# A change to a kernel

A Trainium2 kernel in Tile. Each change is traced through the code before it is run; then its result is given, and at the end why.

## The inputs

From the reference program:

~~~python
D_MODEL = 1024
BATCH = 1
SEQ = 1024
DEPTH = 1
DEC_BATCH = 1
DEC_SEQ = 2048
PAST_LEN = 128
D_MIX = D_MODEL
D_SSM = D_MIX // 2
D_ATTN = D_MIX - D_SSM
SSM_GROUP = 16
N_SSM_GROUPS = D_SSM // SSM_GROUP
SSM_STATE = 64
HEAD_DIM = 64
N_HEADS = D_ATTN // HEAD_DIM
N_KV_HEADS = 2
GQA_GROUP = N_HEADS // N_KV_HEADS
WINDOW = 128
BLOCK = 128
N_BUCKETS = 32
MAX_DISTANCE = 128
RMS_EPS = 1e-6
NEG_INF = -1e30
STEP_MIN = 0.001
STEP_MAX = 0.1
D_IN_PROJ = 2 * D_SSM + D_ATTN + 2 * N_KV_HEADS * HEAD_DIM + D_ATTN
SPLITS = (D_SSM, 2 * D_SSM, 2 * D_SSM + D_ATTN,
          2 * D_SSM + D_ATTN + N_KV_HEADS * HEAD_DIM,
          2 * D_SSM + D_ATTN + 2 * N_KV_HEADS * HEAD_DIM)
kernel_name = "hymba_s5_window_gqa_encoder"
_first_inputs = setup_inputs
_narrow_inputs = setup_inputs
~~~

The reference program's inputs, by name, type and shape:

~~~text
x_prompt: float32 [1, 1024, 1024]
x_sample: float32 [1, 2048, 1024]
norm_w: float32 [1, 1024]
w_in: float32 [1, 1024, 2304]
lam_re: float32 [1, 2, 32, 64]
lam_im: float32 [1, 2, 32, 64]
log_step: float32 [1, 2, 32]
b_re: float32 [1, 2, 32, 64, 16]
b_im: float32 [1, 2, 32, 64, 16]
c_re: float32 [1, 2, 32, 16, 64]
c_im: float32 [1, 2, 32, 16, 64]
d_skip: float32 [1, 32, 16]
w_glu: float32 [1, 512, 512]
b_glu: float32 [1, 512]
ssm_norm_w: float32 [1, 512]
sink: float32 [1, 8]
attn_norm_w: float32 [1, 512]
w_out: float32 [1, 1024, 1024]
rel_bias: float32 [32, 8]
final_norm_w: float32 [1024]
~~~

## The kernel

This version passes the check below. Parts that the changes do not touch are left out, as marked.

~~~python
import math
from contextlib import ExitStack
import numpy as np
import concourse.bass as bass
import concourse.tile as tile
from concourse import mybir
from concourse._compat import with_exitstack
F32 = mybir.dt.float32
F32R = mybir.dt.float32r
BF16 = mybir.dt.bfloat16
I32 = mybir.dt.int32
AF = mybir.ActivationFunctionType
ALU = mybir.AluOpType
PSUM = bass.MemoryType.PSUM
DRAM = bass.MemoryType.DRAM
P = 128
SEQS = (1024, 2048)
NTOK = sum(SEQS)
DM = 1024
KM = DM // P
HALF = 512
NH = 8
HD = 64
NG = 32
NDG = 64
GH = 16
T = 8
UNIT = 1024
NU = NTOK // UNIT
UC = UNIT // T
CH = 256
NBLK = NTOK // P
EPS = 1e-6
NEG = -1e30
COL_U, COL_Z, COL_Q, COL_V = 0, 512, 1024, 1664
QK = 640
VZ = 640
def f32(t):
    return t.bitcast(F32)
# ... lines 40 to 42 left out
def hymba_layer_kernel(ctx, tc, x, xt, w_in, nw, lre, lim, lstep, bre, bim, cre, cim, dsk, w_glu, bglu,
                       snw, anw, sink, w_out, relb, fnw, ident_d, flip_d, onehot, out):
    nc = tc.nc
    V, A, G, TE = nc.vector, nc.scalar, nc.gpsimd, nc.tensor
    def pool(name, bufs=1, side=None, space=None):
        kw = {"reuse_waits": "tile"}
        if space is DRAM:
            kw = {}
        if space is not None:
            kw["space"] = space
        if side is not None:
            kw["side"] = side
        return tc.tile_pool(name=name, bufs=bufs, **kw)
    def load(dst, src):
        nc.sync.dma_start(out=dst, in_=src)
    def store(dst, src):
# ... lines 59 to 71 stand in the diff
    csc = dp.tile([P, NDG, P], F32, name="csc")
    msc = dp.tile([P, NG, P], F32, name="msc")
    bvsc = dp.tile([NH, 512], F32, name="bvsc")
    ident = cp.tile([P, P], F32, name="ident")
    load(ident, ident_d)
    nw_sb = cp.tile([P, KM], F32, name="nw_sb")
    load(nw_sb, nw)
    nwq_sb = cp.tile([P, KM], F32, name="nwq_sb")
    V.tensor_scalar_mul(nwq_sb, nw_sb, 0.125)
    ones = cp.tile([P, 1], F32, name="ones")
    V.memset(ones, 1.0)
    ssq = cp.tile([P, NBLK], F32, name="ssq")
    rstd = cp.tile([P, NBLK], F32, name="rstd")
    ssq_s = cp.tile([P, NBLK], F32, name="ssq_s")
    rs_s = cp.tile([P, NBLK], F32, name="rs_s")
    sq_s = cp.tile([P, NBLK], F32, name="sq_s")
# ... lines 88 to 92 left out
    nsgn = cp.tile([P, 1], F32, name="nsgn")
    V.memset(nsgn[0:64], 1.0)
    V.memset(nsgn[64:128], -1.0)
    rsp = ctx.enter_context(pool("rsp", bufs=2))
    def rsqrt(eng, dst, src, n, scale, sq=None):
        v = rsp.tile([P, n], F32, tag=f"rv{n}", name="rv")
        eng.tensor_scalar(out=v, in0=src, scalar1=scale, scalar2=EPS, op0=ALU.mult, op1=ALU.add)
        yi = rsp.tile([P, n], I32, tag=f"ry{n}", name="ry")
        eng.tensor_scalar(out=yi, in0=v.bitcast(I32), scalar1=-0.5, scalar2=1597463007.0,
# ... lines 102 to 127 stand in the diff
        TE.matmul(ps, lhsT=wh, rhs=xl, start=False, stop=False)
        TE.matmul(ps, lhsT=wl, rhs=xh, start=False, stop=last)
    def ssm_prep(prep, prep2, pps):
        cnt = [0]
        def sm(n=NDG, dt=F32, p=prep2):
            cnt[0] += 1
            return p.tile([P, n], dt, tag=f"s{cnt[0]}", name=f"s{cnt[0]}")
        def tt(o, a, b, op):
            V.tensor_tensor(out=o, in0=a, in1=b, op=op)
        def ts(o, a, s1, op0, s2=None, op1=None):
            if op1 is None:
# ... lines 139 to 142 left out
        for h in range(2):
            load(lr[64 * h:64 * h + 64], lre)
            load(li[64 * h:64 * h + 64], lim)
        load(dt, lstep.partition_broadcast(P) if len(lstep.shape) == 1 else
             bass.AP(tensor=lstep.tensor, offset=lstep.offset, ap=[[0, P], [1, NDG]]))
        MAGIC = 12582912.0
        def exp_(o, xin):
            xc, n, r, p, h, e1, e2 = sm(), sm(), sm(), sm(), sm(), sm(dt=I32), sm(dt=I32)
            ts(xc, xin, -174.0, ALU.max, 174.0, ALU.min)
            ts(n, xc, 1.4426950408889634, ALU.mult, MAGIC, ALU.add)
# ... lines 153 to 168 left out
        mag, th = sm(), sm()
# ... lines 170 to 178 left out
        for cc in (c1, c2, c3):
# ... lines 180 to 182 left out
        A.activation(out=sn, in_=th, func=AF.Sin)
# ... lines 184 to 186 left out
        A.activation(out=cs, in_=kk, func=AF.Sin)
# ... lines 188 to 193 left out
        nr, den, q1, q2, cr, ci, cis = sm(), sm(), sm(), sm(), sm(), sm(), sm()
# ... lines 195 to 198 left out
        V.reciprocal(out=den, in_=den)
# ... lines 200 to 219 left out
        V.tensor_copy(out=a_r, in_=pr[:, T])
# ... lines 221 to 226 left out
        G.tensor_copy(out=pbr[:, :, bw], in_=pr[:, :, bw])
# ... lines 228 to 256 left out
        NB = 8
        for dg0 in range(0, NDG, NB):
            slot = 1 if dg0 < NG else 0
            st = prep2.tile([P, NB, T, GH], F32, tag="bst", name="bst", bufs=2)
            s2 = prep2.tile([P, NB, T, GH], F32, tag="bst2", name="bst2", bufs=1)
            eng = V if dg0 % (4 * NB) else G
# ... lines 263 to 266 left out
                ps = pps.tile([P, 4, P], F32, tag="pp", name="pstr")
# ... lines 268 to 273 left out
    def ssm_prep_c(prep, prep3, pps, xb, pcr, pci):
# ... lines 275 to 283 left out
        V.tensor_tensor(out=dd, in0=ident[0:GH, 0:GH].unsqueeze(1).to_broadcast([GH, NG, GH]),
                        in1=ds_sb.unsqueeze(2).to_broadcast([GH, NG, GH]), op=ALU.mult)
        NB = 4
        W = T * GH
        for g0 in range(0, NG, NB):
            sts = []
            for d in range(2):
                st = prep3.tile([P, NB, T + 1, GH], F32, tag=f"cst{d}", name=f"cst{d}", bufs=2)
                s2 = prep3.tile([P, NB, T + 1, GH], F32, tag=f"cs2{d}", name=f"cs2{d}", bufs=1)
                eng = V if (g0 // NB) % 2 == 0 or d == 0 else G
                dg0 = d * NG + g0
                bp = lambda t: view(t, dg0, [[1, NB], [NDG, T + 1], [0, GH]])
                bx = lambda t: view(t, dg0 * GH, [[GH, NB], [0, T + 1], [1, GH]])
                eng.tensor_tensor(out=st, in0=bx(c1), in1=bp(pcr), op=ALU.mult)
                eng.tensor_tensor(out=s2, in0=bx(c2), in1=bp(pci), op=ALU.mult)
                eng.tensor_tensor(out=st, in0=st, in1=s2, op=ALU.add)
                o = 1 if d == 0 else 0
                store(csc[:, dg0:dg0 + NB], st[:, :, o:o + T].rearrange("p g t h -> p g (t h)"))
                sts.append(st)
            e = prep3.tile([GH, NB, 15 * GH], F32, tag="e", name="e", bufs=2)
            ps = [pps.tile([P, 4, P], F32, tag="pp", name=f"psk{d}") for d in range(2)]
            for i in range(NB):
                for d in range(2):
                    o = 0 if d == 0 else 1
                    TE.matmul(ps[d][0:GH, i], lhsT=xb[:, d * NG + g0 + i],
                              rhs=sts[d][:, i, o:o + T].rearrange("p t h -> p (t h)"), start=True, stop=True)
            V.tensor_tensor(out=e[:, :, W - GH:W], in0=ps[0][0:GH, :, 0:GH], in1=dd[:, g0:g0 + NB], op=ALU.add)
            V.tensor_tensor(out=e[:, :, W - GH:W], in0=ps[1][0:GH, :, W - GH:W], in1=e[:, :, W - GH:W], op=ALU.add)
            A.copy(out=e[:, :, W:], in_=ps[0][0:GH, :, GH:])
            A.copy(out=e[:, :, 0:W - GH], in_=ps[1][0:GH, :, 0:W - GH])
            for j in range(T):
                store(msc[GH * j:GH * j + GH, g0:g0 + NB], e[:, :, (T - 1 - j) * GH:(T - 1 - j) * GH + W])
# ... lines 316 to 324 stand in the diff
        V.memset(S[:, NG:NDG, nk:nk + 1], 0.0)
        NB = 4
        per = 512 // nk
        n = 0
        for g0 in range(0, NG, NB):
            u = load_u(up, units, g0, NB)
            for d in range(2):
                dg0 = d * NG + g0
# ... lines 333 to 339 stand in the diff
                    if n % 2:
                        V.tensor_copy(out=dst, in_=ps)
                    else:
                        A.copy(out=dst, in_=ps)
                    n += 1
    def scan(tp, S, nk):
        row = nk + 1
        def col(k, p0, p1):
            f = 1 + k
            b = NG * row + nk - 1 - k
            s = S[p0:p1]
            return view(s, f, [[b - f, 2], [row, NG]])
        v2 = lambda t: t.rearrange("p (d g) -> p d g", d=2)
        for k in range(1, nk):
            t1 = tp.tile([P, NDG], F32, tag="t1", name="t1", bufs=2)
            t2 = tp.tile([P, NDG], F32, tag="t2", name="t2", bufs=2)
            V.tensor_tensor(out=v2(t2[0:64]), in0=col(k - 1, 64, 128), in1=v2(a_i[64:128]), op=ALU.mult)
            V.tensor_tensor(out=v2(t2[64:128]), in0=col(k - 1, 0, 64), in1=v2(a_i[0:64]), op=ALU.mult)
            V.tensor_tensor(out=v2(t1), in0=col(k - 1, 0, P), in1=v2(a_r), op=ALU.mult)
            V.tensor_tensor(out=v2(t1), in0=v2(t1), in1=col(k, 0, P), op=ALU.add)
            V.tensor_tensor(out=col(k, 0, P), in0=v2(t1), in1=v2(t2), op=ALU.add)
    def c_map(up, pps, S, units, nk):
        NB = 4
        per = 512 // nk
        for g0 in range(0, NG, NB):
            u = load_u(up, units, g0, NB)
            m = up.tile([P, NB, P], F32, tag="m", name="m", bufs=2)
            load(m, msc[:, g0:g0 + NB])
            c = up.tile([P, 2, NB, P], F32, tag="c", name="c", bufs=2)
# ... lines 369 to 387 stand in the diff
    pps = p1.enter_context(pool("ps1", space=PSUM))
    wh = wp.tile([P, KM, 1024], F32R, name="w1h")
    wl = wp.tile([P, KM, 1024], F32R, name="w1l")
    usts = {}
    def rms_chunk(c):
        for b in (2 * c, 2 * c + 1):
            xr = wp.tile([P, DM], F32, tag="xtok", name="xtok", bufs=2)
            load(xr, x[b * P:(b + 1) * P])
            jk = wp.tile([P, DM], BF16, tag="jk", name="jk", bufs=1)
            A.activation(out=jk, in_=xr, func=AF.Square, accum_out=ssq[:, b:b + 1])
        rsqrt(G, rstd[:, 2 * c:2 * c + 2], ssq[:, 2 * c:2 * c + 2], 2, 1.0 / DM)
        ps = pps.tile([P, CH], F32, tag="pr", name="psr", bufs=1)
        for i in range(2):
            TE.matmul(ps[:, i * P:(i + 1) * P], lhsT=rstd[:, 2 * c + i:2 * c + i + 1].to_broadcast([P, P]),
                      rhs=ident, start=True, stop=True)
        rr = wp.tile([P, CH], F32, tag="rr", name="rr", bufs=2)
# ... lines 404 to 444 stand in the diff
    with pool("bm1", side=right) as up:
# ... lines 446 to 480 stand in the diff
        for ft in range(5):
            ps = pps.tile([P, CH], F32, tag="pj", name="psq", bufs=3)
            f = slice(ft * P, (ft + 1) * P)
            for k in range(KM):
                mm3(ps, qh[:, k, f], ql[:, k, f], hi[:, k], lo[:, k], k == 0, k == KM - 1)
# ... lines 486 to 493 stand in the diff
        for i in range(2):
            b = 2 * c + i
            tk = slice(i * P, (i + 1) * P)
            pv = [pps.tile([P, 320], F32, tag="pv", name="psv", bufs=4) for _ in range(2)]
            for k in range(KM):
                for xx, ww, st, sp_ in ((hi, vh, k == 0, False), (hi, vl, False, False), (lo, vh, False, k == KM - 1)):
                    for n in range(2):
                        TE.matmul(pv[n], lhsT=xx[:, k, tk], rhs=ww[:, k, n * 320:(n + 1) * 320], start=st, stop=sp_)
            vt = wp.tile([P, P], F32, tag="vt", name="vt", bufs=2)
            zt = wp.tile([P, HALF], F32, tag="zat", name="zat", bufs=2)
            rb = rstd[:, b:b + 1]
# ... lines 505 to 511 stand in the diff
    woh = p4c.tile([P, KM, DM], F32R, name="woh")
    wol = p4c.tile([P, KM, DM], F32R, name="wol")
    bias = p4c.tile([P, NH, 384], F32, name="bias")
    fn_sb = p4c.tile([P, DM], F32, name="fn_sb")
    sk = p4c.tile([P, NH], F32, name="sk")
    nsk = p4c.tile([P, NH], F32, name="nsk")
    def p4_consts(tp, pps):
        wsc = tp.tile([P, 8], F32, name="wsc")
        load(wsc[:, 0:4], snw)
        load(wsc[:, 4:8], anw)
        V.tensor_scalar_mul(wsc[:, 0:4], wsc[:, 0:4], 0.5)
        for k in range(KM):
            split_w(woh[:, k], wol[:, k], tp, w_out[k * P:(k + 1) * P], DM, wsc[:, k:k + 1])
        load(fn_sb, bass.AP(tensor=fnw.tensor, offset=fnw.offset, ap=[[0, P], [1, DM]]))
        load(sk, bass.AP(tensor=sink.tensor, offset=sink.offset, ap=[[0, P], [1, NH]]))
        V.tensor_scalar_mul(nsk, sk, -1.0)
        rb = tp.tile([33, NH], F32, name="rb")
        V.memset(rb, NEG)
        load(rb[0:32], relb)
        oh = tp.tile([33, 512], F32, name="oh")
# ... lines 532 to 538 stand in the diff
        store(bvsc, bv)
# ... lines 540 to 546 stand in the diff
        c_map(up, pps, S_s, [1, 2], 2 * UC)
    es_s.close()
    with pool("ps4", space=PSUM, bufs=2) as pps, pool("glu") as gp:
        wgh = gp.tile([P, 4, HALF], F32R, name="wgh")
        wgl = gp.tile([P, 4, HALF], F32R, name="wgl")
        for k in range(4):
            split_w(wgh[:, k], wgl[:, k], gp, w_glu[k * P:(k + 1) * P], HALF, 1.0)
        hb = gp.tile([P, 4], F32, name="hb")
        load(hb, bglu)
        V.tensor_scalar_mul(hb, hb, 0.5)
        with pool("p4ct") as tp:
            p4_consts(tp, pps)
        for un in range(NU):
# ... lines 560 to 566 stand in the diff
                glo = gp.tile([P, 4, 512], F32R, tag="glo", name="glo", bufs=2)
                cs = slice(64 * hf, 64 * hf + 64)
                gv = [gr[ft][:, :, cs].rearrange("p j c -> p c j") for ft in range(4)]
                nat = lambda t: t.rearrange("p (c j) -> p c j", j=T)
                for ft in range(4):
                    A.copy(out=nat(ghi[:, ft]), in_=gv[ft])
                    eng = G if ft % 2 else V
                    eng.tensor_tensor(out=nat(glo[:, ft]), in0=gv[ft], in1=nat(f32(ghi[:, ft])), op=ALU.subtract)
                sqs = []
                for ot in range(4):
                    ps = pps.tile([P, 512], F32, tag="pg", name="psg", bufs=3)
                    f = slice(ot * P, (ot + 1) * P)
                    for k in range(4):
                        mm3(ps, wgh[:, k, f], wgl[:, k, f], ghi[:, k], glo[:, k], k == 0, k == 3)
                    t = gp.tile([P, 512], F32, tag="gt", name="gt_", bufs=2)
                    A.activation(out=t, in_=ps, func=AF.Tanh, bias=hb[:, ot:ot + 1], scale=0.5)
                    V.scalar_tensor_tensor(out=nat(t), in0=nat(t), scalar=1.0, in1=gv[ot], op0=ALU.add, op1=ALU.mult)
                    sq = gp.tile([P, 512], F32, tag="gsq", name="gsq", bufs=5)
                    A.activation(out=sq, in_=t, func=AF.Square)
                    sqs.append(sq)
                    zt = gp.tile([P, 512], F32, tag="gz", name="gz", bufs=2)
                    load(zt, zssc[un][f, hf * 512:(hf + 1) * 512])
                    eng = V if ot % 2 else G
                    eng.tensor_tensor(out=zt, in0=t, in1=zt, op=ALU.mult)
                    store(yssc[un][f, hf * 512:(hf + 1) * 512], zt)
                pq = pps.tile([P, 4], F32, tag="pq", name="psq_", bufs=1)
                for i in range(4):
                    for ot in range(4):
                        TE.matmul(pq[:, i:i + 1], lhsT=sqs[ot][:, i * P:(i + 1) * P], rhs=ones,
                                  start=ot == 0, stop=ot == 3)
                b0 = un * 8 + hf * 4
                V.tensor_copy(out=ssq_s[:, b0:b0 + 4], in_=pq)
# ... lines 599 to 605 stand in the diff
        n = s // P
        for b in range(n):
# ... lines 608 to 613 stand in the diff
        m = (w1 - w0) * P
        tk = slice((s0 + w0) * P, (s0 + w1) * P)
        kt = p4.tile([P, 2, 2, (SB + 2) * P], F32R, tag="kt", name="kt", bufs=2)
# ... lines 617 to 736 stand in the diff
    large = 8 + sum((n >= t).astype(np.int64) for t in (12, 16, 23, 32, 46, 64, 91))
    bucket = np.where(rel > 0, 16, 0) + np.where(n < 8, n, large)
    bucket = np.where(n <= P, bucket, 32)
    return (bucket[None, :] == np.arange(33)[:, None]).astype(np.float32)
def layout(inp):
    a = {k: np.asarray(v) for k, v in inp.items()}
    x = np.concatenate([a["x_prompt"][0], a["x_sample"][0]], axis=0)
    dgp = lambda t: t[0].transpose(2, 0, 1).reshape(64, NDG)
# ... lines 745 to 755 stand in the diff
    import concourse.bacc as _bacc
    from concourse.bass_utils import run_bass_kernel_spmd as _run
    nc = _bacc.Bacc("TRN2", target_bir_lowering=False, num_devices=1)
    arrays, args = {}, []
    for i, a in enumerate(layout(inputs)):
        a = np.ascontiguousarray(a)
        arrays[f"in_{i}_dram"] = a
        args.append(nc.dram_tensor(f"in_{i}_dram", a.shape, mybir.dt.from_np(a.dtype), kind="ExternalInput").ap())
    args.append(nc.dram_tensor("out_0_dram", (NTOK, DM), F32, kind="ExternalOutput").ap())
# ... lines 765 to 769 left out
~~~

## The check

Each version is built for the chip and then run in the instruction-level simulator with its race detector on. The run must end, and the outputs must be finite and agree with the reference within bounds. A version can fail by a data race, a semaphore race, a deadlock, NaN or inf, wrong values, a read of memory that it has not written, or a refusal by the build. The simulator fills memory that was never written with NaN and refuses most reads of bytes that still belong to an earlier tile. Tile gives a tile its slot at its first write; tiles of one tag take their slots in the order in which the code first writes them, while other ready work may be reordered; a deadlock over slots is found when the kernel is built.

## Change 1, to the kernel above

~~~diff
--- before.py
+++ after.py
@@ -59,13 +59,13 @@
         nc.sync.dma_start(out=dst, in_=src)
     cp = ctx.enter_context(pool("const"))
     dp = ctx.enter_context(pool("scratch", space=DRAM))
-    usc = [dp.tile([T, NG, GH, UC], F32, name=f"usc{u}") for u in range(NU)]
-    gsc = [dp.tile([T, NG, GH, UC], F32, name=f"gsc{u}") for u in range(NU)]
+    usc = [dp.tile([T, GH, NG, UC], F32, name=f"usc{u}") for u in range(NU)]
+    gsc = [dp.tile([T, GH, NG, UC], F32, name=f"gsc{u}") for u in range(NU)]
     zssc = [dp.tile([HALF, UNIT], F32, name=f"zssc{u}") for u in range(NU)]
     yssc = [dp.tile([HALF, UNIT], F32, name=f"yssc{u}") for u in range(NU)]
     qkh = dp.tile([QK, NTOK], F32, name="qkh")
     qkl = dp.tile([QK, NTOK], F32, name="qkl")
-    vsc = dp.tile([NTOK, P], F32, name="vsc")
+    vsc = dp.tile([NTOK, 2 * P], F32, name="vsc")
     zasc = dp.tile([NTOK, HALF], F32, name="zasc")
     rrsc = dp.tile([P, NTOK], F32, name="rrsc")
     bsc = dp.tile([P, NDG, P], F32, name="bsc")
@@ -102,26 +102,35 @@
                           op0=ALU.mult, op1=ALU.add)
         y = yi.bitcast(F32)
         b = rsp.tile([P, n], F32, tag=f"rb{n}", name="rb")
-        for it in range(4):
-            eng.tensor_tensor(out=b, in0=y, in1=y, op=ALU.mult)
-            eng.tensor_tensor(out=b, in0=b, in1=v, op=ALU.mult)
+        for it in range(3):
+            if n == 1:
+                eng.tensor_scalar(out=b, in0=y, scalar1=y, scalar2=v, op0=ALU.mult, op1=ALU.mult)
+            else:
+                eng.tensor_tensor(out=b, in0=y, in1=y, op=ALU.mult)
+                eng.tensor_tensor(out=b, in0=b, in1=v, op=ALU.mult)
             eng.tensor_scalar(out=b, in0=b, scalar1=-0.5, scalar2=1.5, op0=ALU.mult, op1=ALU.add)
-            d = dst if it == 3 else y
+            d = dst if it == 2 else y
             eng.tensor_tensor(out=d, in0=y, in1=b, op=ALU.mult)
         if sq is not None:
             eng.tensor_tensor(out=sq, in0=dst, in1=v, op=ALU.mult)
-    def split_w(hi, lo, wr, src, n, scale):
-        raw = wr.tile([P, n], F32, tag="wraw", name="wraw")
+    def split_w(hi, lo, wr, src, n, scale, bufs=3):
+        raw = wr.tile([P, n], F32, tag="wraw", name="wraw", bufs=bufs)
         load(raw, src)
         A.activation(out=hi, in_=raw, func=AF.Copy, scale=scale)
         V.scalar_tensor_tensor(out=lo, in0=raw, scalar=scale, in1=f32(hi), op0=ALU.mult, op1=ALU.subtract)
-    def load_x(xp, c, raw_bufs):
-        raw = xp.tile([P, KM, CH], F32, tag="xraw", name="xraw", bufs=raw_bufs)
-        load(raw, xt[:, c * CH:(c + 1) * CH].rearrange("(k p) t -> p k t", p=P))
+    def load_x(xp, c, parts=1, mid=None):
+        raw = xp.tile([P, KM, CH], F32, tag="xraw", name="xraw", bufs=1)
         hi = xp.tile([P, KM, CH], F32R, tag="xhi", name="xhi", bufs=2)
         lo = xp.tile([P, KM, CH], F32R, tag="xlo", name="xlo", bufs=2)
-        A.activation(out=hi, in_=raw, func=AF.Copy)
-        G.tensor_tensor(out=lo, in0=raw, in1=f32(hi), op=ALU.subtract)
+        n = KM // parts
+        for i in range(parts):
+            s = slice(i * n, (i + 1) * n)
+            if mid is not None:
+                mid(i)
+            load(raw[:, s], xt[:, c * CH:(c + 1) * CH].rearrange("(k p) t -> p k t", p=P)[:, s])
+            A.activation(out=hi[:, s], in_=raw[:, s], func=AF.Copy)
+            eng = V if parts > 1 and i % 2 == 0 else G
+            eng.tensor_tensor(out=lo[:, s], in0=raw[:, s], in1=f32(hi[:, s]), op=ALU.subtract)
         return hi, lo
     def mm3(ps, wh, wl, xh, xl, first, last):
         TE.matmul(ps, lhsT=wh, rhs=xh, start=first, stop=False)
@@ -316,9 +325,7 @@
     def load_u(up, units, g0, ng):
         u = up.tile([P, ng, len(units) * UC], F32, tag="ug", name="ug", bufs=2)
         for n, un in enumerate(units):
-            for j in range(T):
-                load(u[GH * j:GH * j + GH, :, n * UC:(n + 1) * UC],
-                     usc[un][j, g0:g0 + ng].rearrange("g h c -> h g c"))
+            load(u[:, :, n * UC:(n + 1) * UC], usc[un][:, :, g0:g0 + ng].rearrange("j h g c -> (j h) g c"))
         return u
     def b_map(up, pps, S, units, nk):
         V.memset(S[:, 0:NG, 0:1], 0.0)
@@ -333,7 +340,7 @@
                 bm = up.tile([P, NB, P], F32, tag="bm", name="bm", bufs=3)
                 load(bm, bsc[:, dg0:dg0 + NB])
                 for i0 in range(0, NB, per):
-                    ps = pps.tile([P, per, nk], F32, tag="pm", name="psb")
+                    ps = pps.tile([P, per, nk], F32, tag="pm", name="psb", bufs=2)
                     for i in range(per):
                         TE.matmul(ps[:, i], lhsT=bm[:, i0 + i], rhs=u[:, i0 + i], start=True, stop=True)
                     dst = S[:, dg0 + i0:dg0 + i0 + per, 1 - d:1 - d + nk]
@@ -369,19 +376,18 @@
             for d in range(2):
                 load(c[:, d], csc[:, d * NG + g0:d * NG + g0 + NB])
             for i0 in range(0, NB, per):
-                ps = pps.tile([P, per, nk], F32, tag="pm", name="psc")
+                ps = pps.tile([P, per, nk], F32, tag="pm", name="psc", bufs=2)
                 for i in range(per):
                     gi = i0 + i
                     TE.matmul(ps[:, i], lhsT=m[:, gi], rhs=u[:, gi], start=True, stop=False)
                     TE.matmul(ps[:, i], lhsT=c[:, 0, gi], rhs=S[:, g0 + gi, 0:nk], start=False, stop=False)
                     TE.matmul(ps[:, i], lhsT=c[:, 1, gi], rhs=S[:, NG + g0 + gi, 1:1 + nk],
                               start=False, stop=True)
-                yt = up.tile([P, per, nk], F32, tag="yt", name="yt", bufs=3)
+                yt = up.tile([P, per, nk], F32, tag="yt", name="yt", bufs=2)
                 A.activation(out=yt, in_=ps, func=AF.Gelu_apprx_tanh)
                 for n, un in enumerate(units):
-                    for j in range(T):
-                        store(gsc[un][j, g0 + i0:g0 + i0 + per].rearrange("g h c -> h g c"),
-                              yt[GH * j:GH * j + GH, :, n * UC:(n + 1) * UC])
+                    store(gsc[un][:, :, g0 + i0:g0 + i0 + per].rearrange("j h g c -> (j h) g c"),
+                          yt[:, :, n * UC:(n + 1) * UC])
     right = "right"
     p1 = ExitStack()
     wp = p1.enter_context(pool("w1"))
@@ -404,41 +410,60 @@
         A.copy(out=rr, in_=ps)
         store(rrsc[:, c * CH:(c + 1) * CH], rr)
         return rr
+    def w1_half(h, k):
+        s = slice(h * 512, (h + 1) * 512)
+        split_w(wh[:, k, s], wl[:, k, s], wp, w_in[k * P:(k + 1) * P, COL_U + h * 512:COL_U + (h + 1) * 512],
+                512, nw_sb[:, k:k + 1], bufs=4)
     def p1_chunk(c):
         un, cc = divmod(c, UNIT // CH)
-        hi, lo = load_x(wp, c, 1)
+        if c == 0:
+            hi, lo = load_x(wp, c, parts=4, mid=lambda i: (w1_half(0, 2 * i), w1_half(0, 2 * i + 1)))
+        else:
+            hi, lo = load_x(wp, c)
         rr = rms_chunk(c)
+        if c == 0:
+            for k in range(KM):
+                w1_half(1, k)
         nc_ = CH // T
+        pss = {}
+        def proj(ft, k):
+            if k == 0:
+                pss[ft] = pps.tile([P, CH], F32, tag="pj", name="psj", bufs=4)
+            f = slice(ft * P, (ft + 1) * P)
+            mm3(pss[ft], wh[:, k, f], wl[:, k, f], hi[:, k], lo[:, k], k == 0, k == KM - 1)
+        if c == 0:
+            for k in range(KM):
+                for ft in range(4):
+                    proj(ft, k)
         for ft in range(8):
-            ps = pps.tile([P, CH], F32, tag="pj", name="psj", bufs=3)
-            for k in range(KM):
-                f = slice(ft * P, (ft + 1) * P)
-                mm3(ps, wh[:, k, f], wl[:, k, f], hi[:, k], lo[:, k], k == 0, k == KM - 1)
-            if ft < 4:
-                if cc == 0:
-                    usts[ft] = wp.tile([P, T, UC], F32, tag="ust", name=f"ust{ft}", bufs=4)
-                perm = lambda t: t.rearrange("p (c j) -> p c j", j=T)
-                V.tensor_tensor(out=usts[ft][:, :, cc * nc_:(cc + 1) * nc_].rearrange("p j c -> p c j"),
-                                in0=perm(ps), in1=perm(rr), op=ALU.mult)
-                if cc == UNIT // CH - 1:
-                    store(usc[un][:, 8 * ft:8 * ft + 8].rearrange("j g h c -> (g h) j c"), usts[ft])
-            else:
-                zt = wp.tile([P, CH], F32, tag="zt", name="zt", bufs=2)
-                V.tensor_tensor(out=zt, in0=ps, in1=rr, op=ALU.mult)
-                A.activation(out=zt, in_=zt, func=AF.Silu)
-                store(zssc[un][(ft - 4) * P:(ft - 3) * P, cc * CH:(cc + 1) * CH], zt)
-    for h in range(2):
-        for k in range(KM):
-            s = slice(h * 512, (h + 1) * 512)
-            split_w(wh[:, k, s], wl[:, k, s], wp, w_in[k * P:(k + 1) * P, COL_U + h * 512:COL_U + (h + 1) * 512],
-                    512, nw_sb[:, k:k + 1])
+            if c or ft >= 4:
+                for k in range(KM):
+                    proj(ft, k)
+            ps = pss[ft]
+            with tc.high_priority():
+                p1_evac(ft, c, un, cc, nc_, ps, rr)
+    def p1_evac(ft, c, un, cc, nc_, ps, rr):
+        if ft < 4:
+            if cc == 0:
+                usts[ft] = wp.tile([P, T, UC], F32, tag="ust", name=f"ust{ft}", bufs=4)
+            perm = lambda t: t.rearrange("p (c j) -> p c j", j=T)
+            V.tensor_tensor(out=usts[ft][:, :, cc * nc_:(cc + 1) * nc_].rearrange("p j c -> p c j"),
+                            in0=perm(ps), in1=perm(rr), op=ALU.mult)
+            if cc == UNIT // CH - 1:
+                store(usc[un][:, 4 * ft:4 * ft + 4].rearrange("j h g c -> (h g) j c"), usts[ft])
+        else:
+            zt = wp.tile([P, CH], F32, tag="zt", name="zt", bufs=2)
+            V.tensor_tensor(out=zt, in0=ps, in1=rr, op=ALU.mult)
+            A.activation(out=zt, in_=zt, func=AF.Silu)
+            store(zssc[un][(ft - 4) * P:(ft - 3) * P, cc * CH:(cc + 1) * CH], zt)
+    SPLIT = 4
+    for c in range(SPLIT):
+        p1_chunk(c)
     with pool("prep", side=right) as prep:
         with pool("prep2", side=right) as prep2:
             r = ssm_prep(prep, prep2, pps)
         with pool("prep3", side=right) as prep3:
             ssm_prep_c(prep, prep3, pps, *r)
-        for c in range(4):
-            p1_chunk(c)
     sp_es = ExitStack()
     spp = sp_es.enter_context(pool("sprompt", side=right))
     S_p = spp.tile([P, NDG, UC + 1], F32, name="S_p")
@@ -446,35 +471,38 @@
         b_map(up, pps, S_p, [0], UC)
     scp = sp_es.enter_context(pool("scan1", side=right))
     scan(scp, S_p, UC)
-    for c in range(4, 12):
+    for c in range(SPLIT, 12):
         p1_chunk(c)
     p1.close()
     es_s = ExitStack()
     ssp = es_s.enter_context(pool("ssample"))
     S_s = ssp.tile([P, NDG, 2 * UC + 1], F32, name="S_s")
-    with pool("ps15", space=PSUM, bufs=4) as pps, pool("m15") as up:
-        c_map(up, pps, S_p, [0], UC)
+    p2 = ExitStack()
+    ww = p2.enter_context(pool("w2w"))
+    qh = ww.tile([P, KM, QK], F32R, name="w2qh")
+    ql = ww.tile([P, KM, QK], F32R, name="w2ql")
+    vh = ww.tile([P, KM, VZ], F32R, name="w2vh")
+    vl = ww.tile([P, KM, VZ], F32R, name="w2vl")
+    with pool("ps15", space=PSUM, bufs=4) as pps:
+        with pool("m15") as up:
+            b_map(up, pps, S_s, [1, 2], 2 * UC)
+        for k in range(KM):
+            r_ = w_in[k * P:(k + 1) * P]
+            split_w(qh[:, k, 0:512], ql[:, k, 0:512], ww, r_[:, COL_Q:COL_Q + 512], 512, nwq_sb[:, k:k + 1], bufs=2)
+            split_w(qh[:, k, 512:640], ql[:, k, 512:640], ww, r_[:, COL_Q + 512:COL_Q + 640], 128, nw_sb[:, k:k + 1], bufs=2)
+        scan(ww, S_s, 2 * UC)
+        for k in range(KM):
+            r_ = w_in[k * P:(k + 1) * P]
+            for s0 in (0, 320):
+                split_w(vh[:, k, s0:s0 + 320], vl[:, k, s0:s0 + 320], ww, r_[:, COL_V + s0:COL_V + s0 + 320], 320,
+                        nw_sb[:, k:k + 1], bufs=2)
+        with pool("m16") as up:
+            c_map(up, pps, S_p, [0], UC)
         sp_es.close()
-        b_map(up, pps, S_s, [1, 2], 2 * UC)
-    p2 = ExitStack()
     wp = p2.enter_context(pool("w2"))
     pps = p2.enter_context(pool("ps2", space=PSUM))
-    scan(wp, S_s, 2 * UC)
-    qh = wp.tile([P, KM, QK], F32R, name="w2qh")
-    ql = wp.tile([P, KM, QK], F32R, name="w2ql")
-    vh = wp.tile([P, KM, VZ], F32R, name="w2vh")
-    vl = wp.tile([P, KM, VZ], F32R, name="w2vl")
-    for k in range(KM):
-        r_ = w_in[k * P:(k + 1) * P]
-        split_w(qh[:, k, 0:512], ql[:, k, 0:512], wp, r_[:, COL_Q:COL_Q + 512], 512, nwq_sb[:, k:k + 1])
-        split_w(qh[:, k, 512:640], ql[:, k, 512:640], wp, r_[:, COL_Q + 512:COL_Q + 640], 128, nw_sb[:, k:k + 1])
-    for k in range(KM):
-        r_ = w_in[k * P:(k + 1) * P]
-        for s0 in (0, 320):
-            split_w(vh[:, k, s0:s0 + 320], vl[:, k, s0:s0 + 320], wp, r_[:, COL_V + s0:COL_V + s0 + 320], 320,
-                    nw_sb[:, k:k + 1])
     for c in range(12):
-        hi, lo = load_x(wp, c, 1)
+        hi, lo = load_x(wp, c)
         rr = wp.tile([P, CH], F32, tag="rr", name="rr2", bufs=2)
         load(rr, rrsc[:, c * CH:(c + 1) * CH])
         tok = slice(c * CH, (c + 1) * CH)
@@ -486,8 +514,9 @@
             t = wp.tile([P, CH], F32, tag="qt", name="qt", bufs=2)
             th = wp.tile([P, CH], F32R, tag="qth", name="qth", bufs=2)
             tl = wp.tile([P, CH], F32R, tag="qtl", name="qtl", bufs=2)
-            V.tensor_tensor(out=t, in0=ps, in1=rr, op=ALU.mult)
-            A.copy(out=th, in_=t)
+            with tc.high_priority():
+                V.tensor_tensor(out=t, in0=ps, in1=rr, op=ALU.mult)
+                A.copy(out=th, in_=t)
             G.tensor_tensor(out=tl, in0=t, in1=f32(th), op=ALU.subtract)
             store(qkh[f, tok], f32(th))
             store(qkl[f, tok], f32(tl))
@@ -505,7 +534,11 @@
             A.activation(out=vt, in_=pv[0][:, 0:128], func=AF.Copy, scale=rb)
             A.activation(out=zt[:, 0:192], in_=pv[0][:, 128:320], func=AF.Silu, scale=rb)
             A.activation(out=zt[:, 192:512], in_=pv[1], func=AF.Silu, scale=rb)
-            store(vsc[b * P:(b + 1) * P], vt)
+            vt2 = wp.tile([P, 2, 2, HD], F32R, tag="vt2", name="vt2", bufs=2)
+            v3 = vt.rearrange("p (k d) -> p k d", k=2)
+            A.copy(out=vt2[:, :, 0], in_=v3)
+            G.tensor_tensor(out=vt2[:, :, 1], in0=v3, in1=f32(vt2[:, :, 0]), op=ALU.subtract)
+            store(vsc[b * P:(b + 1) * P], f32(vt2).rearrange("p k l d -> p (k l d)"))
             store(zasc[b * P:(b + 1) * P], zt)
     p2.close()
     p4c = ctx.enter_context(pool("p4c", side=right))
@@ -532,7 +565,7 @@
         load(oh, onehot)
         fl = tp.tile([P, P], F32, name="fl")
         load(fl, flip_d)
-        ps = pps.tile([P, 512], F32, tag="pm", name="psbv")
+        ps = pps.tile([P, 512], F32, tag="pm", name="psbv", bufs=2)
         TE.matmul(ps[0:NH], lhsT=rb, rhs=oh, start=True, stop=True)
         bv = tp.tile([NH, 512], F32, name="bv")
         V.tensor_copy(out=bv, in_=ps[0:NH])
@@ -540,7 +573,7 @@
         bf = tp.tile([P, NH, 384], F32, name="bf")
         load(bf, bass.AP(tensor=bvsc.tensor, offset=bvsc.offset, ap=[[1, P], [512, NH], [1, 384]]))
         for h in range(NH):
-            ps = pps.tile([P, 512], F32, tag="pm", name="psbf")
+            ps = pps.tile([P, 512], F32, tag="pm", name="psbf", bufs=2)
             TE.matmul(ps[:, 0:384], lhsT=fl, rhs=bf[:, h], start=True, stop=True)
             V.tensor_copy(out=bias[:, h], in_=ps[:, 0:384])
     with pool("ps3", space=PSUM, bufs=2) as pps, pool("m3") as up:
@@ -560,7 +593,7 @@
             gr = []
             for ft in range(4):
                 gt = gp.tile([P, T, UC], F32, tag="gr", name="gr", bufs=5)
-                load(gt, gsc[un][:, 8 * ft:8 * ft + 8].rearrange("j g h c -> (g h) j c"))
+                load(gt, gsc[un][:, 4 * ft:4 * ft + 4].rearrange("j h g c -> (h g) j c"))
                 gr.append(gt)
             for hf in range(2):
                 ghi = gp.tile([P, 4, 512], F32R, tag="ghi", name="ghi", bufs=2)
@@ -599,7 +632,7 @@
         rsqrt(V, rs_s, ssq_s, NBLK, 0.25 / HALF, sq=sq_s)
     p4 = ctx.enter_context(pool("p4"))
     pps = ctx.enter_context(pool("ps5", space=PSUM))
-    SB = 4
+    SB = 2
     blocks = []
     t0 = 0
     for s in SEQS:
@@ -608,6 +641,7 @@
             blocks.append((t0 // P + b, t0 // P, n, b))
         t0 += s
     kw = {}
+    st = {}
     def load_kv(sb, s0, n, b):
         w0 = max(b - 1, 0)
         w1 = min(b + SB + 1, n)
@@ -617,120 +651,211 @@
         for d in range(2):
             for hl, sc in ((0, qkh), (1, qkl)):
                 load(f32(kt[64 * d:64 * d + 64, :, hl, 0:m]), sc[512:640, tk].rearrange("(k d) t -> d k t", k=2))
-        vt = p4.tile([P, SB + 2, P], F32, tag="vt4", name="vt4", bufs=2)
-        load(vt[:, 0:w1 - w0], vsc[tk].rearrange("(b p) f -> p b f", p=P))
+        vt = p4.tile([P, SB + 2, 2 * P], F32R, tag="vt4", name="vt4", bufs=2)
+        load(f32(vt[:, 0:w1 - w0]), vsc[tk].rearrange("(b p) f -> p b f", p=P))
         kw[sb] = (kt, vt, w0)
-    st = {}
-    def stage_a(i):
+    def a_load(i):
         bg, s0, n, b = blocks[i]
         if b % SB == 0:
             load_kv(bg // SB, s0, n, b)
-        if i % 2 == 0:
-            qt = p4.tile([P, NH, 2 * P], F32R, tag="qt4", name="qt4", bufs=2)
-            tk = slice(bg * P, (bg + 2) * P)
-            for hl, sc in ((0, qkh), (1, qkl)):
-                load(f32(qt[64 * hl:64 * hl + 64]), sc[0:512, tk].rearrange("(h d) t -> d h t", d=HD))
-            st["q"] = qt
-        qt = st["q"]
+        qt = p4.tile([P, NH, P], F32R, tag="qt4", name="qt4", bufs=2)
+        tk = slice(bg * P, (bg + 1) * P)
+        for hl, sc in ((0, qkh), (1, qkl)):
+            load(f32(qt[64 * hl:64 * hl + 64]), sc[0:512, tk].rearrange("(h d) t -> d h t", d=HD))
         kt, vt, w0 = kw[bg // SB]
         k0 = max(b - 1, 0)
         k1 = min(b + 2, n)
-        nk = (k1 - k0) * P
-        bo = (k0 - b + 1) * P
-        ko = (k0 - w0) * P
-        q_ = slice((i % 2) * P, (i % 2) * P + P)
-        mx = p4.tile([P, NH], F32, tag="mx", name="mx", bufs=2)
-        sc = []
-        for h in range(NH):
-            kv = h // 4
-            ps = pps.tile([P, 384], F32, tag="sc", name="pssc", bufs=2)
-            TE.matmul(ps[:, 0:nk], lhsT=qt[:, h, q_], rhs=kt[:, kv, 0, ko:ko + nk], start=True, stop=False)
-            TE.matmul(ps[:, 0:nk], lhsT=qt[:, h, q_], rhs=kt[:, kv, 1, ko:ko + nk], start=False, stop=True)
-            s_ = p4.tile([P, 384], F32, tag="s", name="s", bufs=10)
-            V.tensor_tensor_reduce(out=s_[:, 0:nk], in0=ps[:, 0:nk], in1=bias[:, h, bo:bo + nk],
-                                   op0=ALU.add, op1=ALU.max, scale=1.0, scalar=NEG, accum_out=mx[:, h:h + 1])
-            sc.append(s_)
-        nm = p4.tile([P, NH], F32, tag="nm", name="nm", bufs=2)
-        V.scalar_tensor_tensor(out=nm, in0=mx, scalar=-1.0, in1=nsk, op0=ALU.mult, op1=ALU.min)
-        se = p4.tile([P, NH], F32, tag="se", name="se", bufs=2)
-        V.tensor_tensor(out=se, in0=sk, in1=nm, op=ALU.add)
-        den = p4.tile([P, NH], F32, tag="den", name="den", bufs=2)
-        A.activation(out=se, in_=se, func=AF.Exp)
-        for h in range(NH):
-            A.activation(out=sc[h][:, 0:nk], in_=sc[h][:, 0:nk], func=AF.Exp, bias=nm[:, h:h + 1],
-                         accum_out=den[:, h:h + 1])
-        V.tensor_tensor(out=den, in0=den, in1=se, op=ALU.add)
-        V.reciprocal(out=den, in_=den)
-        st[i] = (sc, den, vt, (k0 - w0), (k1 - k0))
-    def stage_b(i):
-        bg = blocks[i][0]
-        sc, den, vt, kb0, nkb = st.pop(i)
-        za = p4.tile([P, HALF], F32, tag="za", name="za", bufs=2)
-        load(za, zasc[bg * P:(bg + 1) * P])
-        po = pps.tile([P, NH, HD], F32, tag="po", name="po", bufs=1)
-        for h in range(NH):
-            pt = pps.tile([P, 3, P], F32, tag="pt", name="pt", bufs=2)
-            for j in range(nkb):
-                TE.transpose(pt[:, j], sc[h][:, j * P:(j + 1) * P], ident)
-            pT = p4.tile([P, 3, P], F32, tag="pT", name="pT", bufs=4)
-            if h % 8 in (1, 4, 6):
-                V.tensor_copy(out=pT[:, 0:nkb], in_=pt[:, 0:nkb])
-            else:
-                A.copy(out=pT[:, 0:nkb], in_=pt[:, 0:nkb])
-            kv = h // 4
-            for j in range(nkb):
-                TE.matmul(po[:, h], lhsT=pT[:, j], rhs=vt[:, kb0 + j, kv * HD:(kv + 1) * HD],
-                          start=j == 0, stop=j == nkb - 1)
+        st[i] = dict(qt=qt, kt=kt, vt=vt, ko=(k0 - w0) * P, bo=(k0 - b + 1) * P, nk=(k1 - k0) * P,
+                     kb0=k0 - w0, nkb=k1 - k0, sc=[None] * NH, bg=bg)
+        for nm in ("mx", "nm", "se", "den"):
+            st[i][nm] = p4.tile([P, NH], F32, tag=nm, name=nm, bufs=3)
+    def a_qk(i, h):
+        d = st[i]
+        nk, ko, bo = d["nk"], d["ko"], d["bo"]
+        ps = pps.tile([P, 384], F32, tag="sc", name="pssc", bufs=2)
+        for hl in range(2):
+            TE.matmul(ps[:, 0:nk], lhsT=d["qt"][:, h], rhs=d["kt"][:, h // 4, hl, ko:ko + nk],
+                      start=hl == 0, stop=hl == 1)
+        s_ = p4.tile([P, 384], F32, tag="s", name="s", bufs=12)
+        V.tensor_tensor_reduce(out=s_[:, 0:nk], in0=ps[:, 0:nk], in1=bias[:, h, bo:bo + nk],
+                               op0=ALU.add, op1=ALU.max, scale=1.0, scalar=NEG, accum_out=d["mx"][:, h:h + 1])
+        d["sc"][h] = s_
+    def a_nm(i, kv):
+        d = st[i]
+        hs = slice(4 * kv, 4 * kv + 4)
+        V.scalar_tensor_tensor(out=d["nm"][:, hs], in0=d["mx"][:, hs], scalar=-1.0, in1=nsk[:, hs],
+                               op0=ALU.mult, op1=ALU.min)
+        V.tensor_tensor(out=d["se"][:, hs], in0=sk[:, hs], in1=d["nm"][:, hs], op=ALU.add)
+    def a_exp(i, h):
+        d = st[i]
+        s_ = d["sc"][h][:, 0:d["nk"]]
+        A.activation(out=s_, in_=s_, func=AF.Exp, bias=d["nm"][:, h:h + 1], accum_out=d["den"][:, h:h + 1])
+        if h % 4 == 3:
+            hs = slice(h - 3, h + 1)
+            A.activation(out=d["se"][:, hs], in_=d["se"][:, hs], func=AF.Exp)
+    def a_den(i, kv):
+        d = st[i]
+        hs = slice(4 * kv, 4 * kv + 4)
+        V.tensor_tensor(out=d["den"][:, hs], in0=d["den"][:, hs], in1=d["se"][:, hs], op=ALU.add)
+        V.reciprocal(out=d["den"][:, hs], in_=d["den"][:, hs])
+    def b_tr(i, h):
+        d = st[i]
+        n = d["nkb"]
+        if h % 4 == 0:
+            for nm in ("ph", "pl"):
+                t = p4.tile([P, 12 * P], F32R, tag=nm, name=nm, bufs=2)
+                d[nm, h // 4] = t[:, 0:4 * n * P].rearrange("p (h j q) -> p h j q", h=4, j=n)
+        pt = pps.tile([P, 3, P], F32, tag="pt", name="pt", bufs=2)
+        for j in range(n):
+            TE.transpose(pt[:, j], d["sc"][h][:, j * P:(j + 1) * P], ident)
+        ph, pl = d["ph", h // 4][:, h % 4], d["pl", h // 4][:, h % 4]
+        A.copy(out=ph, in_=pt[:, 0:n])
+        V.tensor_tensor(out=pl, in0=pt[:, 0:n], in1=f32(ph), op=ALU.subtract)
+    def b_pv(i, kv):
+        d = st[i]
+        n = d["nkb"]
+        pv = pps.tile([P, 4, P], F32, tag="pv", name="pv", bufs=1)
+        for j in range(n):
+            for nm in ("ph", "pl"):
+                TE.matmul(pv, lhsT=d["vt"][:, d["kb0"] + j, kv * P:(kv + 1) * P], rhs=d[nm, kv][:, :, j],
+                          start=j == 0 and nm == "ph", stop=j == n - 1 and nm == "pl")
+        vl_ = p4.tile([HD, 4, P], F32, tag="vlo", name="vlo", bufs=2)
+        A.copy(out=vl_, in_=pv[64:128])
+        V.tensor_tensor(out=vl_, in0=pv[0:64], in1=vl_, op=ALU.add)
+        d["ot"] = vl_
+    def b_out(i, kv):
+        d = st[i]
+        if kv == 0:
+            d["tm"] = pps.tile([P, 512], F32, tag="tm", name="tm", bufs=1)
+        for h in range(4):
+            hh = 4 * kv + h
+            TE.transpose(d["tm"][:, hh * HD:(hh + 1) * HD], d["ot"][:, h], ident[0:64, 0:64])
+    def b_fin(i):
+        d = st[i]
+        bg = d["bg"]
         at = p4.tile([P, HALF], F32, tag="at", name="at", bufs=2)
-        V.tensor_tensor(out=at.rearrange("p (h d) -> p h d", h=NH), in0=po,
-                        in1=den.unsqueeze(2).to_broadcast([P, NH, HD]), op=ALU.mult)
+        V.tensor_tensor(out=at.rearrange("p (h d) -> p h d", h=NH),
+                        in0=d["tm"].rearrange("p (h d) -> p h d", h=NH),
+                        in1=d["den"].unsqueeze(2).to_broadcast([P, NH, HD]), op=ALU.mult)
         jk = p4.tile([P, DM], BF16, tag="jk4", name="jk4", bufs=1)
         ra = p4.tile([P, 1], F32, tag="ra", name="ra", bufs=2)
         A.activation(out=jk[:, 0:HALF], in_=at, func=AF.Square, accum_out=ra)
         rsqrt(G, ra, ra, 1, 1.0 / HALF)
         G.tensor_tensor(out=ra, in0=ra, in1=sq_s[:, bg:bg + 1], op=ALU.mult)
-        V.scalar_tensor_tensor(out=at, in0=at, scalar=ra[:, 0:1], in1=za, op0=ALU.mult, op1=ALU.mult)
-        st["b", i] = at
-    def stage_c(i):
-        bg = blocks[i][0]
-        un, bu = divmod(bg, 8)
-        at = st.pop(("b", i))
+        d["at"], d["ra"] = at, ra
+    def b_gate(i):
+        d = st[i]
+        V.scalar_tensor_tensor(out=d["at"], in0=d["at"], scalar=d["ra"][:, 0:1], in1=d["za"],
+                               op0=ALU.mult, op1=ALU.mult)
+    def c_load(i):
+        d = st[i]
+        un, bu = divmod(d["bg"], 8)
         yt = p4.tile([P, 4, P], F32, tag="ys4", name="ys4", bufs=2)
         load(yt, yssc[un][:, bu * P:(bu + 1) * P].rearrange("(k p) t -> p k t", p=P))
-        xr = p4.tile([P, DM], F32, tag="x4", name="x4", bufs=2)
-        load(xr, x[bg * P:(bg + 1) * P])
+        za = p4.tile([P, HALF], F32, tag="za", name="za", bufs=2)
+        load(za, zasc[d["bg"] * P:(d["bg"] + 1) * P])
+        d.update(za=za, yt=yt)
+    def c_load_x(i):
+        d = st[i]
+        d["x"] = p4.tile([P, DM], F32, tag="x4", name="x4", bufs=3)
+        load(d["x"], x[d["bg"] * P:(d["bg"] + 1) * P])
+    def c_ssm(i):
+        d = st[i]
+        yt = d["yt"]
         mh = p4.tile([P, 8, P], F32R, tag="mh", name="mh", bufs=2)
         ml = p4.tile([P, 8, P], F32R, tag="ml", name="ml", bufs=2)
         A.copy(out=mh[:, 0:4], in_=yt)
         G.tensor_tensor(out=ml[:, 0:4], in0=yt, in1=f32(mh[:, 0:4]), op=ALU.subtract)
-        pm = pps.tile([P, 4, P], F32, tag="pm5", name="pm5", bufs=1)
+        d.update(mh=mh, ml=ml)
+    def c_mix(i):
+        d = st[i]
+        mh, ml = d["mh"], d["ml"]
+        pm = pps.tile([P, 4, P], F32, tag="pv", name="pm5", bufs=1)
         for k in range(4):
-            TE.transpose(pm[:, k], at[:, k * P:(k + 1) * P], ident)
+            TE.transpose(pm[:, k], d["at"][:, k * P:(k + 1) * P], ident)
         A.copy(out=mh[:, 4:8], in_=pm)
         V.tensor_tensor(out=ml[:, 4:8], in0=pm, in1=f32(mh[:, 4:8]), op=ALU.subtract)
-        o = p4.tile([P, DM], F32, tag="o", name="o", bufs=2)
-        pn = [pps.tile([P, 512], F32, tag="pn", name="pn", bufs=2) for _ in range(2)]
-        for k in range(8):
-            for xx, ww, s_, e_ in ((mh, woh, k == 0, False), (mh, wol, False, False), (ml, woh, False, k == 7)):
-                for n in range(2):
-                    TE.matmul(pn[n], lhsT=xx[:, k], rhs=ww[:, k, n * 512:(n + 1) * 512], start=s_, stop=e_)
-        for n in range(2):
-            f = slice(n * 512, (n + 1) * 512)
-            V.scalar_tensor_tensor(out=o[:, f], in0=pn[n], scalar=rs_s[:, bg:bg + 1], in1=xr[:, f],
-                                   op0=ALU.mult, op1=ALU.add)
+    def c_mm(i, n, k):
+        d = st[i]
+        if k == 0:
+            d["pn", n] = pps.tile([P, 512], F32, tag="pn", name="pn", bufs=2)
+        f = slice(n * 512, (n + 1) * 512)
+        mm3(d["pn", n], d["mh"][:, k], d["ml"][:, k], woh[:, k, f], wol[:, k, f], k == 0, k == KM - 1)
+    def c_res(i, n):
+        d = st[i]
+        f = slice(n * 512, (n + 1) * 512)
+        V.scalar_tensor_tensor(out=d["x"][:, f], in0=d["pn", n], scalar=rs_s[:, d["bg"]:d["bg"] + 1],
+                               in1=d["x"][:, f], op0=ALU.mult, op1=ALU.add)
+    def c_fin1(i):
+        d = st[i]
         jk = p4.tile([P, DM], BF16, tag="jk4", name="jk4", bufs=1)
         rf = p4.tile([P, 1], F32, tag="rf", name="rf", bufs=2)
-        A.activation(out=jk, in_=o, func=AF.Square, accum_out=rf)
+        A.activation(out=jk, in_=d["x"], func=AF.Square, accum_out=rf)
         rsqrt(G, rf, rf, 1, 1.0 / DM)
-        V.scalar_tensor_tensor(out=o, in0=o, scalar=rf[:, 0:1], in1=fn_sb, op0=ALU.mult, op1=ALU.mult)
+        d["rf"] = rf
+    def c_fin2(i):
+        d = st.pop(i)
+        o, bg = d["x"], d["bg"]
+        V.scalar_tensor_tensor(out=o, in0=o, scalar=d["rf"][:, 0:1], in1=fn_sb, op0=ALU.mult, op1=ALU.mult)
         store(out[bg * P:(bg + 1) * P], o)
-    for i in range(NBLK + 2):
-        if i < NBLK:
-            stage_a(i)
-        if 1 <= i <= NBLK:
-            stage_b(i - 1)
-        if i >= 2:
-            stage_c(i - 2)
+    def ok(i):
+        return 0 <= i < NBLK
+    def attn_slot(p, h):
+        ia, ib, it, ic, io = p, p - 1, p - 2, p - 3, p - 4
+        if ok(ia):
+            a_qk(ia, h)
+        if ok(it) and h == 0:
+            b_pv(it, 1)
+        if ok(ib):
+            b_tr(ib, h)
+        if h >= 4 and ok(ia):
+            a_exp(ia, h - 4)
+        if h < 4 and ok(ib):
+            a_exp(ib, h + 4)
+        if ok(ic):
+            for j in range(2):
+                c_mm(ic, h // 4, (h % 4) * 2 + j)
+        if h == 0 and ok(io):
+            c_res(io, 1)
+        if h == 4 and ok(ic):
+            c_res(ic, 0)
+        if h == 0 and ok(ib):
+            a_den(ib, 0)
+        if h == 4 and ok(ib):
+            a_den(ib, 1)
+            b_pv(ib, 0)
+        if h == 1:
+            if ok(it):
+                b_out(it, 1)
+            if ok(io):
+                c_fin1(io)
+        if h == 2 and ok(it):
+            b_fin(it)
+            c_ssm(it)
+        if h == 3 and ok(ia):
+            a_nm(ia, 0)
+        if h == 4 and ok(ia + 1):
+            a_load(ia + 1)
+        if h == 5:
+            if ok(ib):
+                b_out(ib, 0)
+            if ok(it):
+                b_gate(it)
+                c_load_x(it)
+            if ok(io):
+                c_fin2(io)
+        if h == 6:
+            if ok(it):
+                c_mix(it)
+            if ok(ib):
+                c_load(ib)
+        if h == 7 and ok(ia):
+            a_nm(ia, 1)
+    with tc.manual_schedule():
+        a_load(0)
+        for p in range(NBLK + 5):
+            for h in range(NH):
+                attn_slot(p, h)
 def t5_onehot():
     rel = np.arange(512) - 255
     n = np.abs(rel)
@@ -745,11 +870,14 @@
     cols = lambda t: t.reshape(-1, P).T
     b4 = lambda t: t[0].transpose(2, 0, 1, 3).reshape(64, NDG, GH)
     c4 = lambda t: t[0].transpose(3, 0, 1, 2).reshape(64, NDG, GH)
+    ssm = np.arange(HALF).reshape(NG, GH).T.ravel()
+    w_in = a["w_in"][0][:, np.concatenate([ssm, HALF + ssm, np.arange(2 * HALF, COL_V + VZ)])]
+    w_out = a["w_out"][0][np.concatenate([ssm, np.arange(HALF, DM)])]
     return [
-        x, x.T, a["w_in"][0], cols(a["norm_w"]), dgp(a["lam_re"]), dgp(a["lam_im"]),
+        x, x.T, w_in, cols(a["norm_w"]), dgp(a["lam_re"]), dgp(a["lam_im"]),
         a["log_step"].reshape(1, NDG), b4(a["b_re"]), b4(a["b_im"]), c4(a["c_re"]), c4(a["c_im"]),
-        a["d_skip"][0].T, a["w_glu"][0], cols(a["b_glu"]), cols(a["ssm_norm_w"]), cols(a["attn_norm_w"]),
-        a["sink"].reshape(1, NH), a["w_out"][0], a["rel_bias"], a["final_norm_w"].reshape(1, DM),
+        a["d_skip"][0].T, a["w_glu"][0][ssm][:, ssm], cols(a["b_glu"][0][ssm]), cols(a["ssm_norm_w"][0][ssm]), cols(a["attn_norm_w"]),
+        a["sink"].reshape(1, NH), w_out, a["rel_bias"], a["final_norm_w"].reshape(1, DM),
         np.eye(P, dtype=np.float32), np.ascontiguousarray(np.eye(P, dtype=np.float32)[::-1]), t5_onehot(),
     ]
 def kernel(**inputs):
~~~

### Trace

**Step 1. Hunks, in order.**
- Scratch: `usc`/`gsc` become `[T, GH, NG, UC]`; `vsc` widens to 256 columns.
- `rsqrt`: three iterations, with pointer scalars when n is 1.
- `split_w`: bufs 3, 4 or 2. `load_x`: optional parts.
- `load_u` and the `c_map` store: one DMA per unit. `pm` bufs 2, `yt` bufs 2.
- Phase 1: `pj` bufs 4, chunk 0 k-outer, `p1_evac`, four chunks before prep.
- Phase 2: pool `ww`, `m15`/`m16`, reordered maps, `vt2`.
- Attention: rewritten as slots under `manual_schedule`, SB 2.
- `layout`: SSM channels permuted.

**Step 2. Permutation.** `ssm = np.arange(HALF).reshape(NG, GH).T.ravel()` makes new channel h*32+g the old g*16+h. Tile ft=1 holds channels 128..255, which are h 4..7 with all g. It is stored to `usc[un][:, 4:8]` as `(h g) j c`, the same order. `load_u` merges `(j h)`: the j stride is 16 times the h stride, so the merge is legal, and partition 16j+h matches the old `GH * j` blocks. The `gsc` store and the `gr` load mirror this. z columns, both sides of `w_glu`, `b_glu`, the norm weight and the `w_out` rows all take `ssm`. The column tail ends at 1664+640 = 2304, equal to D_IN_PROJ. Numbers agree.

**Step 3. rsqrt.** Is three rounds enough? Starting error near 3.4e-2 goes to about 2e-3, 5e-6, then below fp32 rounding. With n=1, (y*y)*v equals the old pair. Is a whole tile accepted as a scalar? `bvsc.tensor` and `bvsc.offset` show that tiles carry an access pattern's fields, and `v` is [P,1] fp32, as is `y`. Both scalars share a dtype, as the Trainium skill's VectorE page asks for that engine. On G all operands are in SBUF. No fault found.

**Step 4. Phase 1 PSUM and order.** Banks: pr 1 + pj 4 + pp 1 + pm 2 = 8, exactly the eight banks. Chunk 0 opens `pss[0..3]` at k=0, four tiles in four slots; each is evacuated before ft=4 needs one. `w1_half(0, ·)` runs in `mid` before `proj` reads `wh[:, k, 0:512]`; `w1_half(1, k)` precedes ft 4..7. `p1_evac` is defined before the first `p1_chunk` call. The `pp` pair on one slot is cleared by reordering: `psk0` takes its four matmuls and two readers without needing `psk1`, then frees the slot.

**Step 5. SBUF totals.** Phase 2 peak:
- `S_s` 65,792
- `ww` 4*20,480 + `wraw` 4,096 + t1/t2 1,024 = 87,040
- `w2`: xraw 8,192; xhi and xlo 32,768; rr 2,048; the q trio 6,144; vt 1,024; zat 4,096; vt2 2,048 = 56,320
- constants: ident 512, small tiles about 600, `a_r`/`a_i` 512; rsp 960; about 2,600

The sum is near 211,750 against about 208 KiB. It fits by about 1.2 KB; lines 88 to 92 are left out and could shift it slightly.

At `m16`: 65,792 + S_p 33,024 + scan1 1,024 + 87,040 + 20,480 + 2,600 = 209,960; fits. With `p4ct`: p4c 81,984 + glu 94,240 + 29,248 + 2,600 = 208,072; fits. Attention: p4 123,392 + 81,984 + 2,600 = 207,976; fits. Phase 1: `w1` is about 142 KiB, and with S_p and bm1 about 188 KiB. Prep itself is partly left out; `w1` grew by 6 KiB.

**Step 6. Phase 2 order.** `b_map` for S_s, then `scan(ww, S_s)`, then `c_map` for S_p before `sp_es.close()`. S_p was scanned in phase 1. `qh` and `vh` are written before the chunk loop. ps15 closes before ps2 opens (pj 3 + pv 4 = 7). `vt2` is [k, l, d] and is stored flat, so columns kv*128..+127 hold 64 hi then 64 lo.

**Step 7. Attention dataflow by slot.** Block i:
- Slots (i,0..7): `a_qk`; `a_nm(0)` at h=3, after heads 0..3; `a_nm(1)` at h=7.
- `a_exp` heads 0..3 at (i,4..7), heads 4..7 at (i+1,0..3).
- `b_tr(h)` at (i+1,h): head 0 reads an exp from (i,4), head 4 one from (i+1,0). All earlier.
- `a_den(0)` at (i+1,0), after the `se` exp at (i,7); `a_den(1)` at (i+1,4), after (i+1,3).
- `b_pv(0)` at (i+1,4), `b_out(0)` at h=5; `b_pv(1)` at (i+2,0), `b_out(1)` at h=1; `b_fin` at (i+2,2).
- `za` loaded at (i+1,6), `b_gate` at (i+2,5), `c_mix` at (i+2,6); `c_mm` across (i+3,0..7); `c_res(0)` at (i+3,4), `c_res(1)` at (i+4,0); fin1 h=1, fin2 h=5.

The last block 23 finishes at p=27; the loop reaches 28. Every dictionary entry is set before use.

**Step 8. Can the fixed order deadlock on slots?** Banks: sc 2, pt 2, pv 1, tm 1, pn 2 = 8.
- `s`: at (p,h) at most 9 live, 12 slots.
- `ph`/`pl`: kv0 is last read at (i+1,4), kv1 at (i+2,0), which stands before `b_tr(ib, 0)`; two suffice.
- `pn`: at (p,0) n=0 is opened while n=1 of the prior block awaits `c_res(io, 1)`; two slots.
- `tm`: freed at h=2, reopened at h=5.
- `vt4`: the tile of group sb-2 is last read at (2sb-1,0) and its slot is rewritten at (2sb-1,4).
- `x4`: p-4, p-3, p-2 live; the store of p-5 was issued at (p-1,5).
- `qt4`, `mh`, `den`: released at least one slot earlier.

No wait points forward in the order.

**Step 9. Operand rules.** `pv` takes 512 fp32 columns, one bank; the group starts at j=0 with `ph` and stops at the last `pl`. `A.copy(out=vl_, in_=pv[64:128])` shifts 64 partitions, then V adds `pv[0:64]` to SBUF: one PSUM input, as the Trainium skill's PSUM page requires. Rows 0..63 carry v_hi and rows 64..127 v_lo, so the sum is the full product. Transposes into `tm` use a 64x64 identity on 64 partitions. G never touches PSUM here. With n=2, `ph` is viewed as 4*2*128 columns and only written columns are read. SB=2 gives at most four blocks, the size of `kt`; both sequences have even block counts, so no group straddles them.

**Step 10. Weighing.** No certain fault appears. The riskiest access is the fixed-order reuse of `vt4`, closed by `b_pv(it, 1)` at h==0 standing before `a_load(ia + 1)` at h==4. What remains is the phase 2 space margin near 1.2 KB and unseen allocator detail, which would be a build refusal. Forecast: it should pass.

Verdict before the run: it passes the check (chance of passing: 81 in 100).

### Result

The version passed the check.

## Why change 1 passed

A near version read memory that it had not written, or went out of bounds:

~~~text
RuntimeError: Attempt to read data for sbuf tensor ph_12072 (id: 1721) accessed memory that's potentially conflicting with
  - glo_11687 (line 600, id: 1664)
  - ghi_11802 (line 599, id: 1677)
~~~

From that version to this one:

~~~diff
--- before.py
+++ after.py
@@ -705,9 +705,9 @@
             for nm in ("ph", "pl"):
                 t = p4.tile([P, 12 * P], F32R, tag=nm, name=nm, bufs=2)
-                d[nm] = t[:, 0:4 * n * P].rearrange("p (h j q) -> p h j q", h=4, j=n)
+                d[nm, h // 4] = t[:, 0:4 * n * P].rearrange("p (h j q) -> p h j q", h=4, j=n)
         pt = pps.tile([P, 3, P], F32, tag="pt", name="pt", bufs=2)
         for j in range(n):
             TE.transpose(pt[:, j], d["sc"][h][:, j * P:(j + 1) * P], ident)
-        ph, pl = d["ph"][:, h % 4], d["pl"][:, h % 4]
+        ph, pl = d["ph", h // 4][:, h % 4], d["pl", h // 4][:, h % 4]
         A.copy(out=ph, in_=pt[:, 0:n])
         V.tensor_tensor(out=pl, in0=pt[:, 0:n], in1=f32(ph), op=ALU.subtract)
@@ -717,7 +717,7 @@
         pv = pps.tile([P, 4, P], F32, tag="pv", name="pv", bufs=1)
         for j in range(n):
-            for pp in (d["ph"], d["pl"]):
-                TE.matmul(pv, lhsT=d["vt"][:, d["kb0"] + j, kv * P:(kv + 1) * P], rhs=pp[:, :, j],
-                          start=j == 0 and pp is d["ph"], stop=j == n - 1 and pp is d["pl"])
+            for nm in ("ph", "pl"):
+                TE.matmul(pv, lhsT=d["vt"][:, d["kb0"] + j, kv * P:(kv + 1) * P], rhs=d[nm, kv][:, :, j],
+                          start=j == 0 and nm == "ph", stop=j == n - 1 and nm == "pl")
         vl_ = p4.tile([HD, 4, P], F32, tag="vlo", name="vlo", bufs=2)
         A.copy(out=vl_, in_=pv[64:128])
~~~

The easiest place to break is slot h=4. `attn_slot` calls `b_tr(ib, h)` before the `h == 4` branch that runs `b_pv(ib, 0)`. At `h % 4 == 0` `b_tr` makes a second pair of `ph`/`pl` tiles for heads 4 to 7, while the pair for heads 0 to 3 has not yet been read.

In the near version both pairs were stored under one name, `d["ph"]`. So at p=1, h=4, the call for block 0 rebinds `d["ph"]` to the new tile, and `b_pv(0, 0)` reads all four heads of it. Only head 4 has been copied in: for n=2 that is 256 of the 1024 columns read. The other 768 were not written under the new tile. The message shows what lay there: a read of `ph_12072` conflicts with `glo_11687` and `ghi_11802`, tiles of the closed `glu` pool.

The passing code keys the views by half, `d[nm, h // 4]`, and `b_pv` reads `d[nm, kv]`. `bufs=2` keeps both pairs live: the kv=1 pair is read by `b_pv(it, 1)` at the next slot's h=0, before `b_tr(ib, 0)` writes again.

The deciding rule, that for most reads bytes must be written under the tile read before the read, comes from the check and the message. A chip run of either version is not run.

The trace in hindsight. The forecast was right. Steps 7 and 8 decided it. Step 7 walked the slots of one block and step 8 gave the `ph`/`pl` lifetimes: kv0 last read at (i+1,4), kv1 at (i+2,0), two slots. Neither says that `b_tr` of head 4 stands before `b_pv(0)` in that slot, nor names the half in the key, so the pass's real hinge was only touched; step 10 put the risk on `vt4`. The totals that step 5 gives in bytes recount from the printed shapes, but one of its figures is off: `w1`, `S_p` and `bm1` come to 188,672 bytes, about 184 KiB and not 188 KiB, which changes nothing. Open doubts settled: the build accepted the phase 2 margin of about 1.2 KB and the left-out prep, and took the tiles passed as scalars. Step 5 rested in part on left-out lines.

To carry over. When a software-pipelined rewrite keeps tiles in a dictionary, check that each key names everything that is live at once: walk one slot in call order and see whether a producer for the next half rebinds the entry before the consumer of the earlier half reads it.
